# A change to a kernel

A Trainium2 kernel in raw Bass. Each change is traced through the code before it is run; then its result is given, and at the end why.

## The inputs

From the reference program:

~~~python
D_MODEL = 1024
BATCH = 1
SEQ = 256
DEPTH = 1
ATTN_HEADS = 8
HEAD_DIM = 64
ATTN_WIDTH = ATTN_HEADS * HEAD_DIM
IDX_HEADS = 8
IDX_DIM = 32
MAX_TOPK_KEYS = 256
Q_BLOCK = 64
SSD_HEADS = 8
SSD_HEAD_DIM = 64
SSD_WIDTH = SSD_HEADS * SSD_HEAD_DIM
SSD_GROUPS = 2
D_STATE = 128
CONV_WIDTH = 4
CHUNK = 128
MIX_WIDTH = ATTN_WIDTH + SSD_WIDTH
PEER_HEADS = 8
N_KEYS = 128
N_EXPERTS = N_KEYS * N_KEYS
PEER_QUERY_DIM = 256
PEER_HALF = PEER_QUERY_DIM // 2
PEER_SUB_TOPK = 16
PEER_TOPK = 16
TOK_BLOCK = 128
ROPE_THETA = 10000.0
LN_EPS = 1e-5
DEEPNORM_ALPHA = (2 * DEPTH) ** 0.25
DEEPNORM_BETA = (8 * DEPTH) ** -0.25
IN_SIZES = (ATTN_WIDTH, ATTN_WIDTH, ATTN_WIDTH, IDX_HEADS * IDX_DIM, IDX_DIM, IDX_HEADS,
            SSD_WIDTH, SSD_WIDTH + 2 * SSD_GROUPS * D_STATE, SSD_HEADS)
IN_WIDTH = sum(IN_SIZES)
SPLIT_POINTS = tuple(sum(IN_SIZES[:i + 1]) for i in range(len(IN_SIZES) - 1))
XBC_WIDTH = SSD_WIDTH + 2 * SSD_GROUPS * D_STATE
~~~

The reference program's inputs, by name, type and shape:

~~~text
x: float32 [1, 256, 1024]
positions: int32 [1, 256]
w_in: float32 [1, 1024, 3376]
conv_w: float32 [1, 4, 1024]
conv_b: float32 [1, 1024]
dt_bias: float32 [1, 8]
a_log: float32 [1, 8]
d_skip: float32 [1, 8]
ssm_norm_w: float32 [1, 512]
w_out: float32 [1, 1024, 1024]
ln1_g: float32 [1, 1024]
ln1_b: float32 [1, 1024]
peer_wq: float32 [1, 1024, 2048]
peer_k1: float32 [1, 128, 128]
peer_k2: float32 [1, 128, 128]
peer_u: float32 [1, 16384, 1024]
peer_v: float32 [1, 16384, 1024]
ln2_g: float32 [1, 1024]
ln2_b: float32 [1, 1024]
~~~

## The kernel

This version passes the check below. Parts that the changes do not touch are left out, as marked.

~~~python
from contextlib import ExitStack
import concourse.bass as bass
import numpy as np
from concourse import mybir
P = 128
D_MODEL, SEQ = 1024, 256
TILES = SEQ // P
KT = D_MODEL // P
HEADS, HEAD_DIM = 8, 64
ATTN_WIDTH = HEADS * HEAD_DIM
IDX_HEADS, IDX_DIM = 8, 32
TOPK_KEYS = min(256, SEQ // 4)
SSD_HEADS, SSD_WIDTH, GROUPS, CONV_WIDTH = 8, 512, 2, 4
GROUP_HEADS = SSD_HEADS // GROUPS
IDX_COLS = IDX_HEADS * IDX_DIM + IDX_DIM + IDX_HEADS
XBC_WIDTH = SSD_WIDTH + 2 * GROUPS * P
CT = XBC_WIDTH // P
# ... lines 18 to 21 left out
PEER_HEADS, N_KEYS, PEER_TOPK = 8, 128, 16
SIDES = 2 * PEER_HEADS
UNITS = TILES * PEER_HEADS
SLOTS = PEER_TOPK
# ... lines 26 to 35 left out
PSUM_BANKS = 8
def psum_jobs():
    both = range(TILES)
    sums = [[("cum_col", t), ("cum_row", t, 0), ("cum_row", t, 1)] for t in both]
    idx_dots = [[("idx_dot", t, g) for g in range(4)] for t in both]
    logits = [[("logits", t, n) for n in range(4)] for t in both]
    probs = [[("T_p", t, n) for n in range(2 * (t + 1))] for t in both]
    outs = [[("out", t, half) for half in range(2)] for t in both]
    jobs = [("proj_idx", t) for t in both] + [("proj_q", t) for t in both] + [("T_idx", t) for t in both] + [("consts",)]
# ... lines 45 to 61 stand in the diff
            oldest = [b for b in oldest if b > 1]
        place[job] = oldest.pop(0)
        oldest.append(place[job])
        filled[place[job]] += 1
# ... lines 66 to 73 stand in the diff
    ALU, ACT, AX = mybir.AluOpType, mybir.ActivationFunctionType, mybir.AxisListType
    job_bank, job_use, bank_uses = bank_plan()
    early = first_slots()
# ... lines 77 to 83 stand in the diff
    with ctx:
        def sb(name, words, dtype=f32):
            return ctx.enter_context(nc.sbuf_tensor(name, [P, words], dtype))
        def sem(name):
            return ctx.enter_context(nc.semaphore(name))
        CHUNK, SLOT = KT * 512, 2 * D_MODEL
        arena = sb("arena", SLOTS * SLOT)
        SCRATCH = 0
        def view(tensor, at, *dims):
            size = int(np.prod(dims))
            flat = tensor[:, at:at + size]
            if len(dims) == 2:
                return flat.rearrange("p (a b) -> p a b", a=dims[0])
            if len(dims) == 3:
                return flat.rearrange("p (a b c) -> p a b c", a=dims[0], b=dims[1])
            return flat
        def chunk(position, columns=512):
            return view(arena, position * CHUNK, KT, columns)
        logits = view(arena, SCRATCH, HEADS, SEQ)
        RAW_LEN = SEQ + CONV_WIDTH - 1
        xbc_raw = view(arena, SCRATCH + 2048, CT, RAW_LEN)
        rope_a = view(arena, SCRATCH + 2048, 512)
        rope_b = view(arena, SCRATCH + 2560, 512)
        at = SCRATCH + 2048 + CT * RAW_LEN
# ... lines 108 to 115 left out
        y_ssd = view(arena, at + 3072, SSD_HEADS, 64)
# ... lines 117 to 126 left out
        peer_q_t = view(mix, 0, PEER_QS, 2, P)
        sum_t = view(mix, 1024, KT, P)
        iq_t, ik_t = view(mix, 2048, 2, SEQ), view(mix, 2560, SEQ)
        rel = [logits, view(mix, 0, HEADS, SEQ)]
        big = sb("big", 4096)
        q_t, k_t, xbc = view(big, 0, 4, SEQ), view(big, 1024, 4, SEQ), view(big, 2048, CT, SEQ)
        mix_t = [xbc[:, :, P:SEQ], view(big, 2048, KT, P)]
        mid = sb("mid", 3584)
# ... lines 135 to 141 stand in the diff
        ln_rows = sb("ln_gb", 2 * D_MODEL)
        ln_gb = view(ln_rows, 0, 2, D_MODEL)
        ident, upper = sb("ident", P), sb("upper", P)
        keys_t = ctx.enter_context(nc.sbuf_tensor("keys_t", [P, 2, P], f32))
        conv_t = sb("conv_t", (CONV_WIDTH + 1) * CT)
        cb_masked = ctx.enter_context(nc.sbuf_tensor("cb_masked", [P, GROUPS, P], f32))
        scores_two = sb("score", 2 * SEQ)
        score, score_rest = scores_two[:, 0:SEQ], scores_two[:, SEQ:]
        one_hot = view(scores_two, 0, 2, 16, 16)
# ... lines 151 to 182 left out
        bank_full = [sem(f"bank_full{n}") for n in range(PSUM_BANKS)]
        bank_free = [sem(f"bank_free{n}") for n in range(PSUM_BANKS)]
        x_in = sem("x_in")
        idx_in = [sem(f"x_t_and_idx_in{part}") for part in range(4)]
        w_names = ["q", "k", "xbc0", "xbc1", "v", "z", "out1", "out0"] + [f"wq{h}" for h in range(PEER_HEADS)]
        w_in_sem = {n: sem(f"w_{n}_in") for n in w_names}
        angles_in, heads_vec_in, keys_in, ln1_in, ln2_in = (sem(n) for n in ("angles_in", "heads_vec_in", "keys_in", "ln1_in", "ln2_in"))
        consts_ready, ident_step = sem("consts_ready"), sem("ident_step")
        vec_step, searches = sem("vec_step"), sem("searches")
        turns_ready, rope_ready = sem("turns_ready"), sem("rope_ready")
        dt_arg_ready, dt_exp_ready, dta_ready = sem("dt_arg_ready"), sem("dt_exp_ready"), sem("dta_ready")
        idx_nat_ready = sem("idx_nat_ready")
        qk_nat_ready = [sem("q_nat_ready"), sem("k_nat_ready")]
# ... lines 196 to 202 stand in the diff
        attn_ready, attn_t_ready = sem("attn_ready"), sem("attn_t_ready")
        rms_arg_ready, rms_ready, y_ready, y_t_ready = (sem(n) for n in ("rms_arg_ready", "rms_ready", "y_ready", "y_t_ready"))
        var_ready, std_ready, h_ready, ln1_done = (sem(n) for n in ("var_ready", "std_ready", "h_ready", "ln1_done"))
        h_t_ready, peer_q_ready, scores_ready = (sem(n) for n in ("h_t_ready", "peer_q_ready", "scores_ready"))
        experts_ready, best_ready, gate_exp_ready, gate_ready = (sem(n) for n in ("experts_ready", "best_ready", "gate_exp_ready", "gate_ready"))
        rows_in = [sem(f"rows_in{j}") for j in range(SLOTS)]
        rows_asked = sem("rows_asked")
        dots_ready, gelu_ready, weight_ready, diag_ready = (sem(n) for n in ("dots_ready", "gelu_ready", "weight_ready", "diag_ready"))
        slot_used, scaled_ready, sum_added = (sem(n) for n in ("slot_used", "scaled_ready", "sum_added"))
        sum_copied, half_back = ([sem(f"{n}{half}") for half in range(2)] for n in ("sum_copied", "half_back"))
        SUM_BACK = 6
        result_ready, out_stored = sem("result_ready"), sem("out_stored")
# ... lines 215 to 218 left out
        def wait_bank(pe, job):
            if use(job) > 1:
                pe.wait_ge(bank_free[job_bank[job]], use(job) - 1)
        def full(job):
            return bank_full[job_bank[job]]
        def free(job):
            return bank_free[job_bank[job]]
        def wait_job(engine, job):
            engine.wait_ge(full(job), use(job))
# ... lines 228 to 230 left out
        w_rows = w_in.rearrange("(k p) n -> p k n", p=P)
        w_out_rows = w_out.rearrange("(k p) n -> p k n", p=P)
        wq_rows = peer_wq.rearrange("(k p) n -> p k n", p=P)
# ... lines 234 to 241 stand in the diff
                return q_halves[k // 4][:, k % 4, :]
            return chunk(places[name], width)[:, k, :]
        block = ctx.enter_context(nc.Block())
# ... lines 245 to 247 left out
        query_order = [job[1:] for job in job_bank if job[0] == "peer_q"]
        score_order = [job[1:] for job in job_bank if job[0] == "key_scores"]
# ... lines 250 to 253 left out
        def queries_of(t, h):
            return peer_q_t[:, query_order.index((t, h)) % PEER_QS, :, :]
        def slots_of(u):
            return early[u * SLOTS:(u + 1) * SLOTS] if isinstance(u, int) and u < EARLY_UNITS else turn
        def fills(u, j):
            slot = slots_of(u)[j]
            if isinstance(u, int) and u < EARLY_UNITS:
                return early[:u * SLOTS + j + 1].count(slot)
            return u - EARLY_UNITS + 1 + early.count(slot)
# ... lines 263 to 278 stand in the diff
                                 accum_out=gate_sum[:, :]).then_inc(gate_exp_ready, 1)
        @block.sync
        def _(sp):
            def load_chunk(name, source, first):
                sp.dma_start(chunk(places[name]), source[:, :, first:first + 512]).then_inc(w_in_sem[name], 16)
            def load_head(h):
                sp.dma_start(head_weights(h), wq_rows[:, :, 2 * P * h:2 * P * (h + 1)]).then_inc(w_in_sem[f"wq{h}"], 16)
            for part in range(4):
                ks = slice(2 * part, 2 * part + 2)
                sp.dma_start(x_t[:, ks, :], x_columns.rearrange("(k p) n -> p k n", p=P)[:, ks, :]).then_inc(idx_in[part], 16)
                sp.dma_start(chunk(places["idx"], IDX_COLS + SSD_HEADS)[:, ks, :],
                             w_idx.rearrange("(k p) n -> p k n", p=P)[:, ks, :]).then_inc(idx_in[part], 16)
            for half in range(2):
                sp.dma_start(q_halves[half], w_rows[:, 4 * half:4 * half + 4, Q0:Q0 + 512]).then_inc(w_in_sem["q"], 16)
            sp.wait_ge(angles_in, 3 * 16)
            sp.wait_ge(heads_vec_in, 3 * 16)
            sp.wait_ge(keys_in, 4 * 16)
            for name in ("k", "xbc0", "xbc1", "v", "z"):
                load_chunk(name, w_rows, columns[name])
            wait_job(sp, ("proj_idx", 1))
            load_chunk("out1", w_out_rows, 512)
            wait_job(sp, ("proj_q", 1))
            sp.dma_start(x_sb, x.rearrange("(t p) n -> p t n", p=P)).then_inc(x_in, 16)
            for place, source in ((norm_w[:, :], ssm_norm_w), (ln_gb[:, 0, :], ln1_g), (ln_gb[:, 1, :], ln1_b)):
                sp.dma_start(place, cast_rows(source)).then_inc(ln1_in, 16)
            wait_job(sp, ("proj_k", 1))
            load_chunk("out0", w_out_rows, 0)
            wait_job(sp, ("idx_dot", 1, 3))
            sp.wait_ge(rel_used, TILES)
# ... lines 308 to 315 stand in the diff
            sp.dma_start(ln_gb[:, 1, :], cast_rows(ln2_b)).then_inc(ln2_in, 16)
            for t in range(TILES):
                for half in range(2):
                    part = slice(half * 512, (half + 1) * 512)
                    sp.wait_ge(result_ready, 2 * t + half + 1)
                    sp.dma_start(out[t * P:(t + 1) * P, part], x_sb[:, t, part]).then_inc(out_stored, 16)
            sp.wait_ge(out_stored, 2 * 16 * TILES)
        @block.gpsimd
        def _(pool):
# ... lines 325 to 330 left out
            pool.affine_select(out=upper[:, :], in_=upper[:, :], compare_op=ALU.is_ge, fill=0.0, base=0,
                               pattern=[[1, P]], channel_multiplier=-1).then_inc(consts_ready, 1)
            pool.affine_select(out=causal[:, P:SEQ], in_=causal[:, P:SEQ], compare_op=ALU.is_ge, fill=NON_CAUSAL, base=0,
# ... lines 334 to 340 stand in the diff
                pool.wait_ge(experts_ready, u + 1)
                for j, slot in enumerate(slots_of(u)):
                    if isinstance(u, int) and u < EARLY_UNITS:
                        if j == 0:
                            pool.sem_inc(rows_asked, 1)
# ... lines 346 to 352 stand in the diff
                        pool.sem_inc(rows_asked, 1)
                    pool.indirect_dma_start(
# ... lines 355 to 360 stand in the diff
                for n in range(2):
                    gather_unit(2 * i + LOOP_FIRST + n, (LOOP_FIRST + n) % 2)
            gather_unit(UNITS - 1, 1)
        @block.tensor
        def _(pe):
# ... lines 366 to 371 left out
            def project(job, name, t, width=512, ks=range(KT)):
                if ks[0] == 0:
                    wait_bank(pe, job)
                for k in ks:
                    if name == "idx" and k % 2 == 0:
                        pe.wait_ge(idx_in[k // 2], 32)
                    last = mm(bank(job)[:, 0:width], lhsT=x_t[:, k, t * P:(t + 1) * P], rhs=weight_rows(name, k, width),
                              start=k == 0, stop=k == KT - 1)
                if ks[-1] == KT - 1:
                    last.then_inc(full(job), 1)
            def project_xbc(t, n, blocks=range(4)):
                job = ("proj_xbc", t, n)
                if blocks[0] == 0:
                    wait_bank(pe, job)
                for c in blocks:
                    for k in range(KT):
                        last = mm(bank(job)[:, c * P:(c + 1) * P], lhsT=weight_rows(f"xbc{n}", k)[:, c * P:(c + 1) * P],
                                  rhs=x_t[:, k, t * P:(t + 1) * P], start=k == 0, stop=k == KT - 1)
                if blocks[-1] == 3:
                    last.then_inc(full(job), 1)
# ... lines 392 to 418 left out
            def logits_of(t):
# ... lines 420 to 429 left out
            def cb_and_xs(t):
                now = slice(t * P, (t + 1) * P)
# ... lines 432 to 438 left out
            def transposed_probs(t):
                pe.wait_ge(probs_ready, t + 1)
                for n in range(2 * (t + 1)):
                    kb, half = n // 2, n % 2
                    transposes(("T_p", t, n), [logits[:, 4 * half + h, kb * P:(kb + 1) * P] for h in range(4)])
            def attend(t):
                job = ("pv", t)
                pe.wait_ge(probs_t_ready, 2 * (t + 1) + 2 * t)
                pe.wait_ge(v_ready, t + 1)
                wait_bank(pe, job)
                for h in range(HEADS):
                    for kb in range(t + 1):
                        last = mm(bank(job)[:, h * HEAD_DIM:(h + 1) * HEAD_DIM], lhsT=probs_t[t][:, kb, h, :],
                                  rhs=v_sb[:, kb, h * HEAD_DIM:(h + 1) * HEAD_DIM], start=kb == 0, stop=kb == t)
                last.then_inc(full(job), 1)
# ... lines 454 to 462 left out
            def transposed_attention(t):
                pe.wait_ge(attn_ready, t + 1)
                transposes(("T_attn", t), [attn[:, 2 * n:2 * n + 2, :].rearrange("p a b -> p (a b)") for n in range(4)])
# ... lines 466 to 468 left out
            def project_out(t, half, ks):
# ... lines 470 to 484 left out
            def queries(t, h):
                job = ("peer_q", t, h)
                pe.wait_ge(w_in_sem[f"wq{h}"], 16)
                pe.wait_ge(h_t_ready, 2 * (t + 1))
                wait_bank(pe, job)
                for n in range(2):
                    for k in range(KT):
                        last = mm(bank(job)[:, n * P:(n + 1) * P], lhsT=head_weights(h)[:, k, n * P:(n + 1) * P],
                                  rhs=h_t[:, k, t * P:(t + 1) * P], start=k == 0, stop=k == KT - 1)
                last.then_inc(full(job), 1)
            def scores_of_keys(t, h):
                job = ("key_scores", t, h)
                pe.wait_ge(peer_q_ready, query_order.index((t, h)) + 1)
                wait_bank(pe, job)
                for n in range(2):
                    last = mm(bank(job)[:, n * P:(n + 1) * P], lhsT=queries_of(t, h)[:, n, :],
                              rhs=keys_t[:, n, :], start=True, stop=True)
                last.then_inc(full(job), 1)
            def sum_slots(u, tile, some=range(SLOTS), first_unit=False, last_unit=False):
                for j in some:
                    pe.wait_ge(scaled_ready, u * SLOTS + j + 1)
                    at = slots_of(u)[j] * SLOT + D_MODEL
# ... lines 507 to 518 left out
            def sum_last_slots(u):
                for j in range(SLOTS):
                    pe.wait_ge(diag_ready, j + 1)
                    for half in range(2):
                        at = slots_of(u)[j] * SLOT + D_MODEL + half * 512
# ... lines 524 to 529 left out
            def sum_group(u, g):
                sum_slots(u, u // PEER_HEADS, slot_groups(u)[g], first_unit=u % PEER_HEADS == 0)
            ATTN, SSD = range(0, 4), range(4, 8)
# ... lines 533 to 558 left out
            for n in range(2):
                pe.wait_ge(w_in_sem[f"xbc{n}"], 16)
# ... lines 561 to 571 left out
            project(("proj_z", 0), "z", 0, ks=range(5, KT))
            project_out(0, 0, ATTN)
            transposed_y(0)
            project_out(0, 1, ATTN)
            for half in range(2):
                project_out(0, half, SSD)
            transposed_qk(0, 1)
# ... lines 579 to 592 stand in the diff
            for g in range(GROUPS):
                heads = slice(g * GROUP_HEADS, (g + 1) * GROUP_HEADS)
# ... lines 595 to 603 stand in the diff
            for g in range(GROUPS):
# ... lines 605 to 659 stand in the diff
                pe.wait_ge(bank_free[n], bank_uses[n])
            sum_back(0)
            with pe.Fori(0, LOOP_TURNS) as i:
                for n in range(2):
                    sum_slots(2 * i + LOOP_FIRST + n, 1)
# ... lines 665 to 668 left out
        def _(act):
# ... lines 670 to 676 left out
            act.dma_start(conv_nat[0:CONV_WIDTH * CT, :], conv_w.rearrange("k (c p) -> (k c) p", p=P)).then_inc(keys_in, 16)
            act.dma_start(conv_nat[CONV_WIDTH * CT:(CONV_WIDTH + 1) * CT, :], conv_b.rearrange("(c p) -> c p", p=P)).then_inc(keys_in, 16)
# ... lines 679 to 688 left out
            for t in range(TILES):
                job, now = ("T_idx", t), slice(t * P, (t + 1) * P)
# ... lines 691 to 703 left out
            def take_qk(s, t):
                job, now = ("T_qk", s, t), slice(t * P, (t + 1) * P)
# ... lines 706 to 711 left out
            def take_xbc(t, n):
                job, now = ("proj_xbc", t, n), slice(t * P, (t + 1) * P)
# ... lines 714 to 725 left out
            def silu_z(t):
                job = ("proj_z", t)
                wait_job(act, job)
                run(z_silu[:, t, :], bank(job)[:, :], ACT.Silu).then_inc(free(job), 1)
                act.wait_ge(free(job), use(job))
                act.sem_inc(z_ready, 1)
            def take_v(t):
                job = ("proj_v", t)
                wait_job(act, job)
                run(v_sb[:, t, :], bank(job)[:, :], ACT.Copy).then_inc(free(job), 1)
                act.wait_ge(free(job), use(job))
                act.sem_inc(v_ready, 1)
# ... lines 738 to 744 left out
            def exp_logits(t):
                nk = (t + 1) * P
                act.wait_ge(logits_ready, t + 1)
                for h in range(HEADS):
                    last = run(logits[:, h, 0:nk], logits[:, h, 0:nk], ACT.Exp, bias=row_max[:, h:h + 1],
                               accum_out=row_sum[:, t * HEADS + h:t * HEADS + h + 1])
                last.then_inc(probs_ready, 1)
            def take_probs(t):
                for n in range(2 * (t + 1)):
                    job = ("T_p", t, n)
                    wait_job(act, job)
                    half = n % 2
                    run(probs_t[t][:, n // 2, 4 * half:4 * half + 4, :], bank_view(job, 4, P), ACT.Copy).then_inc(free(job), 1)
                    act.wait_ge(free(job), use(job))
                    act.sem_inc(probs_t_ready, 1)
            def take_mixed(kind, first, signal, t):
                job = (kind, t)
                wait_job(act, job)
                run(mix_t[t][:, first:first + 4, :], bank_view(job, 4, P), ACT.Copy).then_inc(free(job), 1)
                act.wait_ge(free(job), use(job))
                act.sem_inc(signal, 1)
# ... lines 766 to 768 left out
            def root_of_variance(t):
                act.wait_ge(var_ready, t + 1)
                run(rstd[:, :], rstd[:, :], ACT.Sqrt).then_inc(std_ready, 1)
# ... lines 772 to 777 left out
            def take_state():
                job = ("state",)
                wait_job(act, job)
                run(state_t, bank(job)[:, :], ACT.Copy).then_inc(free(job), 1)
                act.wait_ge(free(job), use(job))
                act.sem_inc(state_ready, 1)
            def take_h(t):
                for half in range(2):
                    job = ("T_h", t, half)
                    wait_job(act, job)
                    run(h_t[:, 4 * half:4 * half + 4, t * P:(t + 1) * P], bank_view(job, 4, P), ACT.Copy).then_inc(free(job), 1)
                    act.wait_ge(free(job), use(job))
                    act.sem_inc(h_t_ready, 1)
            def take_queries(t, h):
                job = ("peer_q", t, h)
                n = query_order.index((t, h))
                if n >= PEER_QS:
                    wait_job(act, ("key_scores", *query_order[n - PEER_QS]))
                wait_job(act, job)
                run(queries_of(t, h), bank_view(job, 2, P), ACT.Copy).then_inc(free(job), 1)
                act.wait_ge(free(job), use(job))
                act.sem_inc(peer_q_ready, 1)
            def take_scores(t, h):
                job = ("key_scores", t, h)
                wait_job(act, job)
                run(scores_at(t * PEER_HEADS + h), bank_view(job, 2 * N_KEYS), ACT.Copy).then_inc(free(job), 1)
                act.wait_ge(free(job), use(job))
                act.sem_inc(scores_ready, 1)
            def weigh_slots(u, parity, g):
# ... lines 807 to 817 left out
                for j in group:
# ... lines 819 to 822 left out
                    else:
                        at = slots_of(u)[j] * SLOT + D_MODEL
# ... lines 825 to 847 left out
            act.wait_ge(consts_t_ready, 1)
# ... lines 849 to 854 left out
            take_v(0)
            take_mixed("T_attn", 0, attn_t_ready, 0)
            silu_z(0)
            root_of_squares(0)
            take_mixed("T_y", 4, y_t_ready, 0)
            take_qk(0, 1)
            take_qk(1, 1)
# ... lines 862 to 925 stand in the diff
            with act.Fori(0, LOOP_TURNS) as i:
                for n in range(2):
                    weigh_unit(2 * i + LOOP_FIRST + n, (LOOP_FIRST + n) % 2)
            weigh_unit(UNITS - 1, 1)
            root_of_variance(2 * TILES - 1)
        @block.vector
        def _(dve):
# ... lines 933 to 937 left out
            def link_to_search(ins):
                link(ins)
                dve.sem_inc(searches, 1)
            tt, ts, stt = nc.vector.tensor_tensor, nc.vector.tensor_scalar, nc.vector.scalar_tensor_tensor
            copy = nc.vector.tensor_copy
            def bank_view(job, *dims):
                n = int(np.prod(dims))
                flat = bank(job)[:, 0:n]
# ... lines 946 to 1030 left out
            def convolve(t, n):
                dve.wait_ge(raw_ready, 2 * t + n + 1)
                for k in range(CONV_WIDTH - 1):
                    for c in range(4 * n, 4 * n + 4):
                        mine = xbc[:, c, t * P:(t + 1) * P]
                        ins = stt(mine, xbc_raw[:, c, t * P + k:t * P + k + P], conv_t[:, k * CT + c:k * CT + c + 1], mine, ALU.mult, ALU.add)
                    if k < CONV_WIDTH - 2:
                        link(ins)
                ins.then_inc(conv_ready, 1)
            def decay_argument(t):
                mine = slice(t * SSD_HEADS, (t + 1) * SSD_HEADS)
# ... lines 1042 to 1059 left out
            def take_logits(t):
# ... lines 1061 to 1072 left out
            def source_side(t):
# ... lines 1074 to 1080 left out
                mine = slice(t * SSD_HEADS, (t + 1) * SSD_HEADS)
# ... lines 1082 to 1094 left out
            def take_attention(t):
# ... lines 1096 to 1099 left out
                if t:
                    wait_job(dve, ("T_attn", t - 1))
                tt(attn, bank_view(job, HEADS, HEAD_DIM), row_inv[:, :].unsqueeze(2).broadcast_to([P, HEADS, HEAD_DIM]),
                   ALU.mult).then_inc(free(job), 1)
                dve.wait_ge(free(job), use(job))
                dve.sem_inc(attn_ready, 1)
            def take_ssd(t):
                wide = lambda a: a.unsqueeze(2).broadcast_to([P, SSD_HEADS, 64])
                if t:
# ... lines 1109 to 1111 left out
                    dve.sem_inc(free(job), 1)
# ... lines 1113 to 1115 left out
                link(tt(y_ssd, bank_view(job, SSD_HEADS, 64), y_ssd, ALU.add))
                dve.sem_inc(free(job), 1)
                flat = y_ssd.rearrange("p a b -> p (a b)")
                dve.wait_ge(z_ready, t + 1)
                link(tt(flat, flat, z_silu[:, t, :], ALU.mult))
                for g in range(GROUPS):
                    part = flat[:, g * 256:(g + 1) * 256]
                    ins = stt(xdt.rearrange("p a b -> p (a b)")[:, g * 256:(g + 1) * 256], part, 1.0, part, ALU.mult, ALU.mult,
                              accum_out=squares[:, g:g + 1])
                link(ins)
                ts(rms[:, :], squares[:, :], 1.0 / 256, LN_EPS, ALU.mult, ALU.add).then_inc(rms_arg_ready, 1)
                dve.wait_ge(rms_ready, t + 1)
                link(nc.vector.reciprocal(rms[:, :], rms[:, :]))
                for g in range(GROUPS):
                    part = slice(g * 256, (g + 1) * 256)
                    ins = stt(flat[:, part], flat[:, part], rms[:, g:g + 1], norm_w[:, part], ALU.mult, ALU.mult)
                ins.then_inc(y_ready, 1)
            def half_stats(t, half, add_half):
                part = slice(half * 512, (half + 1) * 512)
                add_half(t, half, part)
                link(nc.vector.bn_stats(stats[:, 6 * half:6 * half + 6], x_sb[:, t, part]))
            def normalise(t, n, done):
                link(nc.vector.bn_aggr(moments[:, :], stats[:, :]))
                ts(rstd[:, :], moments[:, 1:2], LN_EPS, None, ALU.add).then_inc(var_ready, 1)
# ... lines 1140 to 1145 left out
                for part in halves:
                    stt(x_sb[:, t, part], x_sb[:, t, part], rstd[:, :], ln_gb[:, 1, part], ALU.mult, ALU.add).then_inc(done, 1)
            def add_mixed(t, half, part):
                job = ("out", t, half)
                wait_job(dve, job)
                stt(x_sb[:, t, part], x_sb[:, t, part], ALPHA, bank(job)[:, :], ALU.mult, ALU.add).then_inc(free(job), 1)
# ... lines 1152 to 1157 left out
            copy(conv_t[:, :], bank(job)[:, 2 * P:2 * P + (CONV_WIDTH + 1) * CT]).then_inc(consts_t_ready, 1)
            dve.wait_ge(consts_t_ready, 1)
            dve.sem_inc(free(job), 1)
# ... lines 1161 to 1164 left out
            dve.sem_inc(scratch_roped, 1)
            link(nc.vector.memset(xbc_raw[:, :, 0:CONV_WIDTH - 1], 0.0))
            decay_argument(0)
            take_logits(0)
            sum_scores(1)
            convolve(0, 0)
            select_keys(1, range(0, 3))
            convolve(0, 1)
            select_keys(1, range(3, 5))
            source_side(0)
            take_attention(0)
            select_keys(1, range(5, 7))
            dve.wait_ge(ln1_in, 3 * 16)
            take_ssd(0)
            select_keys(1, range(7, TOPK_KEYS // 8))
            dve.wait_ge(x_in, 16)
            for half in range(2):
# ... lines 1182 to 1187 stand in the diff
                else:
                    sides = side_scores
                    link(copy(sides.rearrange("p a b -> p (a b)"), scores_at(u)))
                dve.sem_inc(searches, 1)
# ... lines 1192 to 1204 left out
            def route_pairs(parity):
                link(tt(cand, top_v[:, 0, :].unsqueeze(2).broadcast_to([P, 16, 16]),
                        top_v[:, 1, :].unsqueeze(1).broadcast_to([P, 16, 16]), ALU.add))
                flat = cand.rearrange("p a b -> p (a b)")
# ... lines 1209 to 1213 left out
                ts(neg_best[:, :], best[:, 0:1], -1.0, None, ALU.mult).then_inc(best_ready, 1)
# ... lines 1215 to 1224 left out
            def finish_gate(u, parity):
                dve.wait_ge(gate_exp_ready, u + 1)
                link(nc.vector.reciprocal(gate_sum[:, :], gate_sum[:, :]))
                ts(gate[:, parity, :], gate_e[:, :], gate_sum[:, :], None, ALU.mult).then_inc(gate_ready, 1)
            def add_sum(t, half, part):
                dve.wait_ge(half_back[half], 1 + 2 * t)
                link(stt(x_sb[:, t, part], x_sb[:, t, part], ALPHA, banks[SUM_BACK + half][:, :], ALU.mult, ALU.add))
                dve.sem_inc(sum_added, 1)
            def dot_slots(u, tile, parity, g):
                for j in slot_groups(u)[g]:
                    slot = slots_of(u)[j]
                    dve.wait_ge(rows_in[slot], 16 * fills(u, j))
                    rows = arena[:, slot * SLOT:slot * SLOT + D_MODEL]
                    ins = stt(rows, x_rows[:, bass.ds(tile * D_MODEL, D_MODEL)], 1.0, rows,
                              ALU.mult, ALU.mult, accum_out=dots[:, parity, j:j + 1])
                ins.then_inc(dots_ready, 1)
            def dot_unit(u, tile, parity):
# ... lines 1242 to 1245 left out
                for g in range(len(slot_groups(u))):
                    dot_slots(u, tile, parity, g)
                    if g == 0 and not last:
                        finish_gate(u + 1, 1 - parity)
            def scores_in(t, h):
                dve.wait_ge(scores_ready, score_order.index((t, h)) + 1)
            scores_in(0, 0)
# ... lines 1253 to 1279 stand in the diff
            scores_in(0, 2)
            route_sides(2)
            dot_slots(1, 0, 1, 1)
# ... lines 1283 to 1290 stand in the diff
                per_unit = count[0] - before + 1
            dve.wait_ge(ln2_in, 32)
            for half in range(2):
                half_stats(0, half, add_sum)
            normalise(0, TILES, result_ready)
# ... lines 1296 to 1326 left out
~~~

## The check

Each version is built for the chip and then run in the instruction-level simulator with its race detector on. The run must end, and the outputs must be finite and agree with the reference within bounds. A version can fail by a data race, a semaphore race, a deadlock, NaN or inf, wrong values, a read of memory that it has not written, or a refusal by the build. The simulator fills memory that was never written with NaN and refuses most reads of bytes that still belong to an earlier tile.

## Change 1, to the kernel above

~~~diff
--- before.py
+++ after.py
@@ -45,17 +45,18 @@
     jobs += [("proj_k", 0)] + idx_dots[0] + [("proj_k", 1), ("T_qk", 0, 0), ("T_qk", 1, 0)] + idx_dots[1] + sums[0] + logits[0]
     jobs += [("proj_xbc", 0, 0), ("proj_xbc", 0, 1)] + probs[0] + [("proj_v", 0), ("cb", 0), ("T_xs", 0), ("pv", 0), ("proj_z", 0)]
     jobs += [("T_attn", 0), ("y_diag", 0), ("out", 0, 0), ("T_y", 0), ("out", 0, 1)]
-    jobs += [("T_qk", 0, 1), ("T_qk", 1, 1), ("T_b",)] + sums[1] + [("T_h", 0, 0), ("T_h", 0, 1), ("peer_q", 0, 0), ("key_scores", 0, 0)]
-    jobs += [("proj_xbc", 1, 0), ("proj_xbc", 1, 1)] + logits[1] + [("proj_z", 1), ("state",), ("proj_v", 1), ("cb", 1), ("T_xs", 1)]
-    jobs += [("y_off",), ("y_diag", 1)] + probs[1] + [("peer_q", 0, 1), ("pv", 1), ("key_scores", 0, 1), ("T_y", 1), ("T_attn", 1)] + outs[1]
-    jobs += [("T_h", 1, 0), ("T_h", 1, 1), ("peer_q", 1, 0), ("key_scores", 1, 0), ("peer_q", 1, 1), ("key_scores", 1, 1)]
-    jobs += [("peer_q", 0, 2), ("key_scores", 0, 2), ("peer_q", 1, 2), ("key_scores", 1, 2)]
-    for h in range(3, PEER_HEADS):
-        jobs += [("peer_q", 0, h), ("peer_q", 1, h), ("key_scores", 0, h), ("key_scores", 1, h)]
+    jobs += [("T_qk", 0, 1), ("T_qk", 1, 1), ("T_b",)] + sums[1] + logits[1] + [("T_h", 0, 0), ("T_h", 0, 1), ("state",)]
+    jobs += [("peer_q", 0, 0), ("key_scores", 0, 0), ("proj_xbc", 1, 0)] + probs[1] + [("proj_xbc", 1, 1), ("proj_z", 1), ("proj_v", 1)]
+    jobs += [("pv", 1), ("peer_q", 0, 1), ("cb", 1), ("T_xs", 1), ("key_scores", 0, 1), ("T_attn", 1), ("y_off",), ("out", 1, 0), ("y_diag", 1)]
+    jobs += [("peer_q", 0, 2), ("out", 1, 1), ("key_scores", 0, 2), ("T_y", 1), ("peer_q", 0, 3), ("key_scores", 0, 3)]
+    jobs += [("T_h", 1, 0), ("T_h", 1, 1), ("peer_q", 1, 0), ("peer_q", 1, 1), ("key_scores", 1, 0), ("peer_q", 1, 2), ("key_scores", 1, 1)]
+    jobs += [("peer_q", 1, 3), ("key_scores", 1, 2), ("key_scores", 1, 3)]
+    for h in range(4, PEER_HEADS):
+        jobs += [("peer_q", 0, h), ("key_scores", 0, h), ("peer_q", 1, h), ("key_scores", 1, h)]
     return jobs
 def bank_plan():
     jobs = psum_jobs()
-    sums_from = jobs.index(("T_p", 1, 0))
+    sums_from = jobs.index(("proj_v", 1))
     place, uses, filled, oldest = {}, {}, [0] * PSUM_BANKS, list(range(PSUM_BANKS))
     for n, job in enumerate(jobs):
         if n == sums_from:
@@ -66,8 +67,10 @@
         uses[job] = filled[place[job]]
     return place, uses, filled
 def first_slots():
-    front = [10, 11, 12, 13, 14, 15, 4]
-    return front + front + [0, 1] + [2, 3] + front + [6, 7, 8, 9, 0, 1, 5]
+    start = [10, 11, 0, 12, 13, 14, 15, 10, 11, 0, 12, 1, 13, 14, 15, 10]
+    grow = [11, 0, 12, 13, 14, 15, 10, 11, 0, 12, 2, 13, 1, 14, 8, 9]
+    ring = [6, 7, 15, 10, 11, 0, 12, 2, 13, 1, 14, 8, 9]
+    return start + grow + 2 * ring + ring[:6] + ring[6:] + ring[:6] + [5, 4, 3]
 def build_layer(nc, x, x_columns, positions, inv_freq, w_idx, w_in, conv_w, conv_b, dt_bias, a_log, d_skip, ssm_norm_w,
                 w_out, ln1_g, ln1_b, peer_wq, peer_k1, peer_k2, expert_uv, ln2_g, ln2_b, out):
     f32, i32, u32 = mybir.dt.float32, mybir.dt.int32, mybir.dt.uint32
@@ -77,7 +80,7 @@
     EARLY_UNITS = len(early) // SLOTS
     LOOP_FIRST, LOOP_TURNS = PEER_HEADS + 1, 3
     assert LOOP_FIRST + 2 * LOOP_TURNS == UNITS - 1
-    LATE_HEADS = {(2, 1): 4, (2, 3): 5, (3, 2): 6, (4, 1): 7}
+    LATE_QUERIES = {4 * 2 + 1 + n: (n % 2, 4 + n // 2) for n in range(2 * (PEER_HEADS - 4))}
     turn = early[-SLOTS:]
     assert len(early) == EARLY_UNITS * SLOTS and sorted(turn) == list(range(SLOTS))
     ctx = ExitStack()
@@ -135,7 +138,8 @@
         v_sb, z_silu = view(mid, 0, TILES, 512), view(mid, 1024, TILES, 512)
         qk_nat = [view(mid, 2048, 2, 512), view(mid, 0, 2, 2 * 512)[:, :, 512:]]
         attn = view(mid, 3072, HEADS, HEAD_DIM)
-        probs_t = [view(mid, 2048, 1, HEADS, P), view(arena, SCRATCH + 2048, TILES, HEADS, P)]
+        tap_product = view(mid, 3072, 4, P)
+        probs_t = [view(mid, 2048, 1, HEADS, P), view(big, 0, TILES, HEADS, P)]
         diag = view(mid, 1024, 8, P)
         cand, cand_rest = view(mid, 2048, 16, 16), view(mid, 2304, 256)
         side_scores, side_rest = view(mid, 2560, 2, N_KEYS), view(mid, 2816, 2, N_KEYS)
@@ -196,7 +200,7 @@
         scratch_roped = sem("scratch_roped")
         idx_t_ready, qk_t_ready, rel_ready, rel_used = (sem(n) for n in ("idx_t_ready", "qk_t_ready", "rel_ready", "rel_used"))
         z_ready, raw_ready, conv_ready, silu_ready, v_ready = (sem(n) for n in ("z_ready", "raw_ready", "conv_ready", "silu_ready", "v_ready"))
-        consts_t_ready = sem("consts_t_ready")
+        consts_t_ready, late_tap = sem("consts_t_ready"), sem("late_tap")
         decay_arg_ready, decay_ready, decay_masked = (sem(n) for n in ("decay_arg_ready", "decay_ready", "decay_masked"))
         logits_ready, probs_ready, probs_t_ready = (sem(n) for n in ("logits_ready", "probs_ready", "probs_t_ready"))
         xs_ready, b_nat_ready, xdt_ready, state_ready = (sem(n) for n in ("xs_ready", "b_nat_ready", "xdt_ready", "state_ready"))
@@ -234,8 +238,8 @@
         columns = {"q": Q0, "k": K0, "z": Z0, "xbc0": X0, "xbc1": X0 + 512, "v": V0}
         q_halves = [view(x_rows, 0, 4, 512), view(ln_rows, 0, 4, 512)]
         def head_weights(h):
-            if h == 1:
-                return view(arena, 5 * SLOT, KT, 2 * P)
+            if h % 4:
+                return view(arena, (6 - h % 4) * SLOT, KT, 2 * P)
             return view(mix, 1024, KT, 2 * P)
         def weight_rows(name, k, width=512):
             if name == "q":
@@ -263,16 +267,16 @@
         def slot_groups(u):
             sizes = (4, 4, 4, 4)
             if isinstance(u, int):
-                if u == 0:
+                if u < 2:
                     sizes = (2,) * 8
                 elif u == UNITS - 1:
                     sizes = (4, 4, 2, 2, 1, 1, 1, 1)
             ends = np.cumsum(sizes).tolist()
             return [range(end - size, end) for size, end in zip(sizes, ends)]
         def groups_done(u, g):
-            if isinstance(u, int) and u == 0:
-                return g + 1
-            return 4 * u + 4 + g + 1
+            if isinstance(u, int) and u < 2:
+                return 8 * u + g + 1
+            return 4 * u + 8 + g + 1
         def exp_gate(act, u):
             act.wait_ge(best_ready, u + 1)
             nc.scalar.activation(gate_e[:, :], best[:, :], ACT.Exp, bias=neg_best[:, :],
@@ -308,8 +312,11 @@
             load_head(0)
             wait_job(sp, ("proj_v", 1))
             load_head(1)
-            for h in range(2, PEER_HEADS):
-                wait_job(sp, ("peer_q", 1, 0 if h == 2 else h - 1))
+            load_head(2)
+            wait_job(sp, ("T_y", 1))
+            load_head(3)
+            for h in range(4, PEER_HEADS):
+                wait_job(sp, ("peer_q", 1, h - 4))
                 load_head(h)
             sp.wait_ge(ln1_done, 1)
             sp.dma_start(ln_gb[:, 0, :], cast_rows(ln2_g)).then_inc(ln2_in, 16)
@@ -334,7 +341,7 @@
                                pattern=[[-1, P]], channel_multiplier=1).then_inc(consts_ready, 1)
             pool.iota(iota16[:, :], pattern=[[1, 16]], base=0, channel_multiplier=0,
                       allow_small_or_imprecise_dtypes=True).then_inc(consts_ready, 1)
-            last_readers = {0: ("T_p", 1, 3), 1: ("pv", 1), 2: ("T_y", 1), 3: ("T_y", 1), 4: ("proj_v", 1), 5: ("peer_q", 1, 1),
+            last_readers = {0: ("T_p", 1, 3), 2: ("T_y", 1), 3: ("peer_q", 1, 7), 4: ("peer_q", 1, 6), 5: ("peer_q", 1, 5),
                             6: ("out", 1, 1), 7: ("out", 1, 1), 8: ("out", 1, 0), 9: ("out", 1, 0), 10: ("proj_xbc", 1, 0),
                             11: ("proj_xbc", 1, 0), 12: ("proj_xbc", 1, 1), 13: ("proj_xbc", 1, 1), 14: ("proj_z", 1), 15: ("proj_z", 1)}
             def gather_unit(u, parity):
@@ -346,7 +353,7 @@
                         before = early[:u * SLOTS + j]
                         if slot in before:
                             pool.wait_ge(slot_used, len(before) - before[::-1].index(slot))
-                        else:
+                        elif slot in last_readers:
                             wait_job(pool, last_readers[slot])
                     else:
                         pool.wait_ge(slot_used, (u - 1) * SLOTS + j + 1)
@@ -355,6 +362,21 @@
                         out=arena[:, slot * SLOT:(slot + 1) * SLOT], out_offset=None, in_=expert_uv,
                         in_offset=bass.IndirectOffsetOnAxis(ap=expert[:, parity, j:j + 1], axis=0),
                     ).then_inc(rows_in[slot], 16)
+                    if isinstance(u, int) and u == 0 and j in LATE_TAPS:
+                        for n, k in LATE_TAPS[j]:
+                            convolve_late(n, k)
+            LATE_TAPS = {2: ((0, 0), (0, 1)), 4: ((0, 2), (1, 0)), 5: ((1, 1),), 6: ((1, 2),)}
+            def convolve_late(n, k):
+                mine, step = xbc[:, 4 * n:4 * n + 4, P:SEQ], 6 * n + 2 * k
+                taps = conv_t[:, k * CT + 4 * n:k * CT + 4 * n + 4].unsqueeze(2).broadcast_to([P, 4, P])
+                if k == 0:
+                    pool.wait_ge(raw_ready, 2 + n + 1)
+                nc.gpsimd.tensor_tensor(tap_product, xbc_raw[:, 4 * n:4 * n + 4, P + k:SEQ + k], taps, ALU.mult).then_inc(late_tap, 1)
+                pool.wait_ge(late_tap, step + 1)
+                nc.gpsimd.tensor_tensor(mine, mine, tap_product, ALU.add).then_inc(late_tap, 1)
+                pool.wait_ge(late_tap, step + 2)
+                if k == CONV_WIDTH - 2:
+                    pool.sem_inc(conv_ready, 1)
             for u in range(LOOP_FIRST):
                 gather_unit(u, u % 2)
             with pool.Fori(0, LOOP_TURNS) as i:
@@ -579,14 +601,9 @@
             transposed_qk(1, 1)
             transposes(("T_b",), [xbc[:, 4 + g, 0:P] for g in range(GROUPS)])
             running_sums(1)
+            logits_of(1)
             transposed_h(0, 0)
             transposed_h(0, 1)
-            queries(0, 0)
-            scores_of_keys(0, 0)
-            project_xbc(1, 0)
-            project_xbc(1, 1)
-            logits_of(1)
-            project(("proj_z", 1), "z", 1)
             job = ("state",)
             pe.wait_ge(b_nat_ready, 1)
             wait_bank(pe, job)
@@ -595,9 +612,26 @@
                 last = mm(bank(job)[:, g * 256:(g + 1) * 256], lhsT=b_nat[:, g, :],
                           rhs=xdt_end[:, heads, :].rearrange("p a b -> p (a b)"), start=True, stop=True)
             last.then_inc(full(job), 1)
-            project(("proj_v", 1), "v", 1)
+            queries(0, 0)
+            scores_of_keys(0, 0)
+            project_xbc(1, 0)
+            transposed_probs(1)
+            project_xbc(1, 1)
+            project(("proj_z", 1), "z", 1)
+            for n in range(2):
+                pe.wait_ge(bank_free[n], bank_uses[n])
+            project(("proj_v", 1), "v", 1, ks=range(0, 4))
+            sum_group(0, 0)
+            project(("proj_v", 1), "v", 1, ks=range(4, KT))
+            sum_group(0, 1)
+            attend(1)
+            sum_group(0, 2)
+            queries(0, 1)
             pe.wait_ge(silu_ready, 4)
             cb_and_xs(1)
+            sum_group(0, 3)
+            scores_of_keys(0, 1)
+            transposed_attention(1)
             job = ("y_off",)
             pe.wait_ge(state_ready, 1)
             wait_bank(pe, job)
@@ -605,55 +639,47 @@
                 last = mm(bank(job)[:, g * 256:(g + 1) * 256], lhsT=xbc[:, 6 + g, P:SEQ],
                           rhs=state_t[:, g * 256:(g + 1) * 256], start=True, stop=True)
             last.then_inc(full(job), 1)
+            sum_group(0, 4)
+            project_out(1, 0, ATTN)
             y_diagonal(1)
-            for n in range(2):
-                pe.wait_ge(bank_free[n], bank_uses[n])
-            sum_group(0, 0)
-            transposed_probs(1)
-            sum_group(0, 1)
-            queries(0, 1)
-            attend(1)
-            scores_of_keys(0, 1)
-            sum_group(0, 2)
+            sum_group(0, 5)
+            queries(0, 2)
+            sum_group(0, 6)
+            project_out(1, 1, ATTN)
+            scores_of_keys(0, 2)
+            sum_group(0, 7)
             transposed_y(1)
-            transposed_attention(1)
-            for half in range(2):
-                project_out(1, half, ATTN)
-            sum_group(0, 3)
+            sum_group(1, 0)
             project_out(1, 0, SSD)
-            sum_group(0, 4)
+            sum_group(1, 1)
             project_out(1, 1, SSD)
-            sum_group(0, 5)
+            sum_group(1, 2)
+            queries(0, 3)
+            sum_group(1, 3)
+            scores_of_keys(0, 3)
             transposed_h(1, 0)
             transposed_h(1, 1)
+            sum_group(1, 4)
             queries(1, 0)
-            sum_group(0, 6)
+            sum_group(1, 5)
+            queries(1, 1)
             scores_of_keys(1, 0)
-            queries(1, 1)
-            sum_group(0, 7)
+            sum_group(1, 6)
+            queries(1, 2)
             scores_of_keys(1, 1)
-            queries(0, 2)
-            scores_of_keys(0, 2)
-            sum_group(1, 0)
-            queries(1, 2)
-            sum_group(1, 1)
+            sum_group(1, 7)
+            queries(1, 3)
             scores_of_keys(1, 2)
-            sum_group(1, 2)
-            queries(0, 3)
-            queries(1, 3)
-            sum_group(1, 3)
-            scores_of_keys(0, 3)
-            scores_of_keys(1, 3)
-            for u in range(EARLY_UNITS, PEER_HEADS - 1):
+            for u in range(2, PEER_HEADS - 1):
                 for g in range(4):
-                    h = LATE_HEADS.get((u, g))
-                    if h:
-                        queries(0, h)
-                        queries(1, h)
+                    now = LATE_QUERIES.get(4 * u + g)
+                    if now:
+                        queries(*now)
                     sum_group(u, g)
-                    if h:
-                        scores_of_keys(0, h)
-                        scores_of_keys(1, h)
+                    if now:
+                        scores_of_keys(*now)
+                    elif (u, g) == (2, 0):
+                        scores_of_keys(1, 3)
             sum_slots(PEER_HEADS - 1, 0, last_unit=True)
             sum_slots(PEER_HEADS, 1, first_unit=True)
             for n in range(4, PSUM_BANKS):
@@ -862,64 +888,67 @@
             take_b()
             root_of_variance(0)
             take_h(0)
+            take_state()
             take_queries(0, 0)
             take_scores(0, 0)
+            exp_logits(1)
             wait_job(act, ("out", 0, 1))
             exp_decay(1)
+            exp_gate(act, 0)
             take_xbc(1, 0)
-            exp_gate(act, 0)
+            take_probs(1)
             take_xbc(1, 1)
-            exp_logits(1)
+            weigh_slots(0, 0, 0)
+            silu_z(1)
             silu_xbc(1, 0)
-            silu_z(1)
+            weigh_slots(0, 0, 1)
+            take_v(1)
+            weigh_slots(0, 0, 2)
+            weigh_slots(0, 0, 3)
             silu_xbc(1, 1)
-            take_state()
-            weigh_slots(0, 0, 0)
-            take_v(1)
-            weigh_slots(0, 0, 1)
-            take_probs(1)
+            take_queries(0, 1)
+            take_scores(0, 1)
+            weigh_slots(0, 0, 4)
+            take_mixed("T_attn", 0, attn_t_ready, 1)
+            weigh_slots(0, 0, 5)
+            take_queries(0, 2)
+            weigh_slots(0, 0, 6)
+            take_scores(0, 2)
+            exp_gate(act, 1)
             root_of_squares(1)
-            take_queries(0, 1)
-            weigh_slots(0, 0, 2)
-            take_scores(0, 1)
+            weigh_slots(0, 0, 7)
             take_mixed("T_y", 4, y_t_ready, 1)
-            take_mixed("T_attn", 0, attn_t_ready, 1)
-            weigh_slots(0, 0, 3)
-            weigh_slots(0, 0, 4)
-            exp_gate(act, 1)
-            weigh_slots(0, 0, 5)
+            weigh_slots(1, 1, 0)
+            weigh_slots(1, 1, 1)
+            weigh_slots(1, 1, 2)
+            take_queries(0, 3)
             root_of_variance(1)
+            weigh_slots(1, 1, 3)
+            take_scores(0, 3)
             take_h(1)
-            weigh_slots(0, 0, 6)
+            weigh_slots(1, 1, 4)
             take_queries(1, 0)
-            weigh_slots(0, 0, 7)
+            exp_gate(act, 2)
+            weigh_slots(1, 1, 5)
+            take_queries(1, 1)
             take_scores(1, 0)
-            take_queries(1, 1)
-            weigh_slots(1, 1, 0)
+            weigh_slots(1, 1, 6)
+            take_queries(1, 2)
             take_scores(1, 1)
-            take_queries(0, 2)
-            take_scores(0, 2)
-            weigh_slots(1, 1, 1)
-            take_queries(1, 2)
-            exp_gate(act, 2)
-            weigh_slots(1, 1, 2)
+            weigh_slots(1, 1, 7)
+            take_queries(1, 3)
             take_scores(1, 2)
-            weigh_slots(1, 1, 3)
-            take_queries(0, 3)
-            take_queries(1, 3)
-            take_scores(0, 3)
-            take_scores(1, 3)
-            for u in range(EARLY_UNITS, PEER_HEADS - 1):
+            for u in range(2, PEER_HEADS - 1):
                 exp_gate(act, u + 1)
                 for g in range(4):
-                    h = LATE_HEADS.get((u, g))
-                    if h:
-                        take_queries(0, h)
-                        take_queries(1, h)
+                    now = LATE_QUERIES.get(4 * u + g)
+                    if now:
+                        take_queries(*now)
                     weigh_slots(u, u % 2, g)
-                    if h:
-                        take_scores(0, h)
-                        take_scores(1, h)
+                    if now:
+                        take_scores(*now)
+                    elif (u, g) == (2, 0):
+                        take_scores(1, 3)
             for u in range(PEER_HEADS - 1, LOOP_FIRST):
                 weigh_unit(u, u % 2)
             root_of_variance(TILES)
@@ -1182,6 +1211,7 @@
                 half_stats(0, half, add_mixed)
             normalise(0, 0, h_ready)
             decay_argument(1)
+            take_logits(1)
             def route_sides(u):
                 if isinstance(u, int):
                     sides = scores_at(u).rearrange("p (s k) -> p s k", s=2)
@@ -1253,27 +1283,19 @@
             route_sides(0)
             route_pairs(0)
             finish_gate(0, 0)
-            convolve(1, 0)
-            convolve(1, 1)
-            take_logits(1)
             dot_slots(0, 0, 0, 0)
+            dot_slots(0, 0, 0, 1)
+            take_attention(1)
+            dot_slots(0, 0, 0, 2)
             source_side(1)
-            dot_slots(0, 0, 0, 1)
-            dot_slots(0, 0, 0, 2)
-            take_ssd(1)
-            take_attention(1)
             dot_slots(0, 0, 0, 3)
             scores_in(0, 1)
             route_sides(1)
             dot_slots(0, 0, 0, 4)
             route_pairs(1)
+            dot_slots(0, 0, 0, 5)
             finish_gate(1, 1)
-            dot_slots(0, 0, 0, 5)
-            for half in range(2):
-                half_stats(1, half, add_mixed)
-            normalise(1, 1, h_ready)
-            dve.wait_ge(h_ready, 2 * TILES)
-            dve.sem_inc(ln1_done, 1)
+            take_ssd(1)
             dot_slots(0, 0, 0, 6)
             dot_slots(0, 0, 0, 7)
             dot_slots(1, 0, 1, 0)
@@ -1283,8 +1305,15 @@
             route_pairs(0)
             dot_slots(1, 0, 1, 2)
             finish_gate(2, 0)
+            for half in range(2):
+                half_stats(1, half, add_mixed)
             dot_slots(1, 0, 1, 3)
-            for u in range(EARLY_UNITS, LOOP_FIRST):
+            normalise(1, 1, h_ready)
+            dve.wait_ge(h_ready, 2 * TILES)
+            dve.sem_inc(ln1_done, 1)
+            for g in range(4, 8):
+                dot_slots(1, 0, 1, g)
+            for u in range(2, LOOP_FIRST):
                 scores_in((u + 1) // PEER_HEADS, (u + 1) % PEER_HEADS)
                 before = count[0]
                 dot_unit(u, u // PEER_HEADS, u % 2)
~~~

### Trace

Step 1, the hunks in order.
- `psum_jobs`, `sums_from`: new job order. Banks 0 and 1 are reserved from `("proj_v", 1)` on.
- `first_slots`: new arena slot sequence for the early units.
- `LATE_HEADS` becomes `LATE_QUERIES`, with keys 9 to 16.
- `tap_product` is added at `mid` words 3072 to 3583. `probs_t[1]` moves from the arena to `big` words 0 to 2047.
- Semaphore `late_tap` is added.
- `head_weights`: heads with `h % 4` of 1, 2, 3 sit in slots 5, 4, 3.
- `slot_groups` and `groups_done`: units 0 and 1 both have 8 groups.
- SP: head loads wait on other jobs.
- Pool: `last_readers` changes, and `convolve_late` runs between gathers of unit 0.
- PE, ACT and DVE: reordered. DVE loses `convolve(1, 0)` and `convolve(1, 1)`.

Step 2, PE order against job order. After `T_b` PE runs `running_sums(1)`, `logits_of(1)`, two `transposed_h`, state, `queries(0, 0)`, its scores, `project_xbc(1, 0)`, probs, `project_xbc(1, 1)`, z, v, pv. The job list has the same sequence. In the tail, `queries(1, 3)` and `scores_of_keys(1, 2)` come before the loop. At (u, g) = (2, 0) the key is 8, absent from `LATE_QUERIES`, so `scores_of_keys(1, 3)` runs there. Key 9 gives (0, 4), key 10 gives (1, 4), key 16 gives (1, 7). That matches the list.

Step 3, group counts. For u = 1, g = 7, `8 * u + g + 1` is 16. For u = 2, g = 0, `4 * u + 8 + g + 1` is 17. The count is continuous.

Step 4, `probs_t[1]` over `q_t` and `k_t`. Does `take_probs(1)` overwrite them while `logits_of(1)` still reads? `take_probs(1)` waits for `("T_p", 1, n)`, issued after `probs_ready` 2, which `exp_logits(1)` gives after `logits_ready` 2. The last logits matmuls therefore precede it. For two tiles the size is 2 * 8 * 128 = 2048 words, ending where `xbc` begins.

Step 5, `mix_t[1]`. `T_attn` of tile 1 goes to `big` 2048 to 2559, xbc channels 0 and 1. PE runs `cb_and_xs(1)` before `transposed_attention(1)`, and the Trainium skill's TensorE page says matmuls complete in program order, so the ACT copy comes after those reads. `y_off` reads channels 6 and 7, which the copy does not touch.

Step 6, operands of `convolve_late`. Pool reads `xbc_raw`, `conv_t`, `xbc` and `tap_product`, all SBUF and all written earlier: `raw_ready` 3 or 4 follows ACT, which has passed `consts_t_ready`. Each add waits on `late_tap` for its product: (n, k) = (0, 0) uses 1 and 2, (1, 2) uses 11 and 12. Slot 1, under `xbc_raw`, is first gathered at j = 11, after the last tap at j = 6 was waited for.

Step 7, `tap_product` shares its 512 words with `attn`. Before the taps: `raw_ready` 3 comes after ACT's `wait_job(act, ("out", 0, 1))`, and PE ran `T_attn` of tile 0 before that, so the old read is closed. After the taps: what keeps `take_attention(1)` behind tap (1, 2)? It writes `attn` after `pv` 1, which needs `v_ready` 2. `take_v(1)` stands after `silu_xbc(1, 0)` but before `silu_xbc(1, 1)`. The DVE has then waited for rows j = 0 to 3, and taps (1, 0), (1, 1), (1, 2) follow gathers j = 4, 5 and 6. No printed line orders those three with the DVE write. The bodies of `silu_xbc` and `weigh_slots` and the start of `take_attention` are left out. This is a serious possible race.

Step 8, the ACT stream against the DVE stream around unit 2. ACT, in order: `weigh_slots(1, 1, 2)`, `take_queries(0, 3)`, `root_of_variance(1)`, `weigh_slots(1, 1, 3)`, `take_scores(0, 3)`, `take_h(1)`, `weigh_slots(1, 1, 4)`, `take_queries(1, 0)`, `exp_gate(act, 2)`. DVE, in order: `route_pairs(0)`, `dot_slots(1, 0, 1, 2)`, `finish_gate(2, 0)`, the two `half_stats(1, half, add_mixed)`, `dot_slots(1, 0, 1, 3)`, `normalise(1, 1, h_ready)`.

Can both advance? `finish_gate(2, 0)` does `dve.wait_ge(gate_exp_ready, u + 1)`, which is 3. The printed increment is in `exp_gate`, `.then_inc(gate_exp_ready, 1)`. ACT has by then called it for units 0 and 1, so the value is 2. The third comes from `exp_gate(act, 2)`.

`root_of_variance(1)` does `act.wait_ge(var_ready, t + 1)`, which is 2. The increment is in `normalise`: `.then_inc(var_ready, 1)`. `normalise(0, 0, h_ready)` gave 1, and the second comes from `normalise(1, 1, h_ready)`, which stands after `finish_gate(2, 0)` on DVE.

So ACT stops at `var_ready` 2 with `exp_gate(act, 2)` behind it, and DVE stops at `gate_exp_ready` 3 with `normalise(1, ...)` behind it. Each engine's stream runs in order, so neither wait can be met.

Step 9, was this cycle absent before? In the old order DVE ran `normalise(1, 1, h_ready)` before `dot_slots(0, 0, 0, 6)`, ahead of `finish_gate(2, 0)`, and ACT ran `root_of_variance(1)` before `exp_gate(act, 2)`. Both streams agreed. The change moved the normalisation behind `finish_gate(2, 0)` without moving `exp_gate(act, 2)` ahead of the root.

Step 10, a second arm. From `proj_v` the banks in turn are six. `("out", 1, 0)` is followed by `y_diag`, `peer_q` (0, 2), `("out", 1, 1)`, `key_scores` (0, 2) and `T_y`, so `peer_q` (0, 3) returns to the bank of `("out", 1, 0)`. `queries(0, 3)` thus waits for `half_stats(1, 0)`, also behind `finish_gate(2, 0)`, and ACT may already stop at `take_queries(0, 3)`. The result is the same cycle, met one line earlier.

Step 11, an earlier stop? Pool's j = 2 waits `T_p` (1, 3), which PE issues before `project_xbc(1, 1)`. Taps of n = 0 need `raw_ready` 3 only. `silu_xbc(1, 0)` waits for tap (0, 2) after j = 4, whose slot 13 needs `proj_xbc` (1, 1). Nothing printed loops there, so the run gets as far as unit 1.

Step 12, weighing. The cycle of step 8 rests wholly on printed lines and holds on every schedule. The race of step 7 would come earlier in time, but it depends partly on bodies left out. The forecast is a hang, with the data race on `attn` and `tap_product` as the main alternative.

Verdict before the run: it deadlocks (chance of passing: 3 in 100).

### Result

The version failed with a data race.

~~~text
RaceCondition: Single-core race (core 0)
WRITE(mid) without proper synchronization with prior op READ(mid) which is Pool instruction #31, but this WRITE is only synchronized with Pool instructions through #23.
Prior Instruction I-176 :  PL TensorTensor wait:S[late_tap]>=11 out=[dt.float32@big_set+3200:[[4096, 128], [256, 4], [1, 128]]] in=[dt.float32@big_set+3200:[[4096, 128], [256, 4], [1, 128]], dt.float32@mid_set+3072:[[3584, 128], [1, 512]]] op=AluOpType.add  update:S[late_tap]++1
Current Instruction I-5328 : DVE TensorTensor wait:S[bank_full3]>=5 out=[dt.float32@mid_set+3072:[[3584, 128], [1, 512]]] in=[dt.float32@bank7_set:[[512, 128], [1, 512]], dt.float32@row_inv_set:[[8, 128], [1, 8], [0, 64]]] op=AluOpType.mult  update:S[bank_free7]++1
~~~

## Trying a fix

Step 7 found this: Pool #31, the add of tap (1, 2), reads `tap_product` at `mid` 3072 while I-5328 writes `attn`, ordered only through #23. DVE needs `late_tap` 12. The cycle of step 8, and its like at `exp_gate(act, 1)`, need ACT reordered too.

~~~diff
--- before.py
+++ after.py
@@ -905,6 +905,6 @@
             take_v(1)
             weigh_slots(0, 0, 2)
+            silu_xbc(1, 1)
             weigh_slots(0, 0, 3)
-            silu_xbc(1, 1)
             take_queries(0, 1)
             take_scores(0, 1)
@@ -912,9 +912,9 @@
             take_mixed("T_attn", 0, attn_t_ready, 1)
             weigh_slots(0, 0, 5)
+            exp_gate(act, 1)
+            root_of_squares(1)
             take_queries(0, 2)
             weigh_slots(0, 0, 6)
             take_scores(0, 2)
-            exp_gate(act, 1)
-            root_of_squares(1)
             weigh_slots(0, 0, 7)
             take_mixed("T_y", 4, y_t_ready, 1)
@@ -922,4 +922,5 @@
             weigh_slots(1, 1, 1)
             weigh_slots(1, 1, 2)
+            exp_gate(act, 2)
             take_queries(0, 3)
             root_of_variance(1)
@@ -929,5 +930,4 @@
             weigh_slots(1, 1, 4)
             take_queries(1, 0)
-            exp_gate(act, 2)
             weigh_slots(1, 1, 5)
             take_queries(1, 1)
@@ -1286,4 +1286,5 @@
             dot_slots(0, 0, 0, 0)
             dot_slots(0, 0, 0, 1)
+            dve.wait_ge(late_tap, 12)
             take_attention(1)
             dot_slots(0, 0, 0, 2)
~~~

Six taps give `late_tap` 12, and gathers 5 and 6 need nothing behind `take_attention(1)`. ACT now gives gates 1 and 2 and the root of squares before it needs dots that DVE takes later. `silu_xbc(1, 1)` moves ahead of group 3 because `source_side(1)` likely waits for `T_xs`. Left-out waits in `weigh_slots` and `source_side`, and buffers such as `scores_at`, may still hide a fault. Chance of passing: 52 in 100.

The patched version passed the check.

The run confirms that `late_tap` 12 closes the race and that nothing else stops the version in the simulator; it was not run on a chip. The wait orders the shared words truly, giving up the overlap of the first part of `take_attention(1)` with the taps. Moving `tap_product` to words that nothing else uses at that time would also close the race, but the printed lines do not show whether there are any. The `silu_xbc(1, 1)` move guesses at left-out lines, and no run tested it or the gate moves alone.

## Why change 1 failed

The rule comes from the message and from the Trainium skill's architecture page: engines run in parallel, and unsynchronised access to one memory is a real hazard. Before the change no tap product shared these words: DVE convolved tile 1 itself, and its fused `stt` needs no product buffer. On a chip a late Pool product could overwrite `attn`, or DVE could spoil the tap sum; not run.

The trace in hindsight. Step 7 found this race, down to the three taps of n = 1. Step 12 then ranked it below the cycle of step 8, though it granted that the race would come earlier in time. The printed code left little room for that doubt. `take_attention(1)` stands right after `dot_slots(0, 0, 0, 1)`, long before `finish_gate(2, 0)`, and no printed wait links it to the n = 1 taps.

Step 8's cycle still follows from the printed lines, and step 10's bank count also holds, six jobs apart. That hang was not run. The patched version lacks it: `exp_gate(act, 2)` now precedes `take_queries(0, 3)` and `root_of_variance(1)`.

Step 11 erred in saying that the run gets as far as unit 1, since the race stopped it in unit 0. Step 8 very likely erred too, in counting `exp_gate(act, 1)` as done by then. DVE's `finish_gate(1, 1)` needs `exp_gate(act, 1)`, which ACT reaches only after `weigh_slots(0, 0, 6)`. DVE runs `dot_slots(0, 0, 0, 6)` only after `finish_gate(1, 1)` and `take_ssd(1)`, and `take_ssd(1)` waits for `rms_ready` 2, so for `root_of_squares(1)`, which is also behind `weigh_slots(0, 0, 6)`. The body of `weigh_slots` is left out, but it very likely waits for its group's dots, which makes an earlier cycle in unit 0. The patched version moves `exp_gate(act, 1)` and `root_of_squares(1)` ahead of `weigh_slots(0, 0, 6)`.

Step 6 left out that `xbc_raw`, 8 * 259 words from 2048, runs 24 words into slot 2. Slot 2 is first gathered after `start`, so nothing breaks.

To carry over. When work moves to another engine with a scratch view laid over an existing buffer, check both ends: the buffer's last use must be ordered before the view's first write, and the view's last use before the buffer's next write. With a race detector on, a missing order reached earlier in the run is reported before a later deadlock.
